# A change to a kernel

A Trainium2 kernel in Tile. Each change is traced through the code before it is run; then its result is given, and at the end why.

## The inputs

From the reference program:

~~~python
D_MODEL = 1024
BATCH = 1
SEQ = 1024
DEPTH = 1
GRID_W = 64
CTX_LEN = 256
N_HEADS = 8
QK_NOPE_DIM = 64
QK_ROPE_DIM = 32
V_HEAD_DIM = 64
Q_LORA_RANK = 256
KV_LORA_RANK = 128
ATTN_WIDTH = N_HEADS * V_HEAD_DIM
MLA_IN_WIDTH = Q_LORA_RANK + KV_LORA_RANK + QK_ROPE_DIM
ROPE_BASE = 10000.0
SOFTMAX_SCALE = (QK_NOPE_DIM + QK_ROPE_DIM) ** -0.5
Q_BLOCK = 128
SSM_WIDTH = D_MODEL - ATTN_WIDTH
SSM_GROUP = 16
N_SSM_GROUPS = SSM_WIDTH // SSM_GROUP
SSM_STATE = 64
DT_MIN = 0.001
DT_MAX = 0.1
IN_PROJ_WIDTH = MLA_IN_WIDTH + SSM_WIDTH
MIX_WIDTH = ATTN_WIDTH + SSM_WIDTH
N_EXPERT_GROUPS = 4
EXPERTS_PER_GROUP = 8
N_EXPERTS = N_EXPERT_GROUPS * EXPERTS_PER_GROUP
EXPERT_TOP_K = 2
D_FF_EXPERT = 256
ALPHA = (2 * DEPTH) ** 0.25
BETA = (8 * DEPTH) ** -0.25
EPS = 1e-6
kernel_name = "hymba_mla_s5_hmoe_deepnorm_dit"
_first_inputs = setup_inputs
_narrow_inputs = setup_inputs
~~~

The reference program's inputs, by name, type and shape:

~~~text
x: float32 [1, 1024, 1024]
c: float32 [1, 1024]
ctx: float32 [1, 256, 1024]
c_ctx: float32 [1024]
w_ada: float32 [1, 1024, 6144]
b_ada: float32 [1, 6144]
w_in: float32 [1, 1024, 928]
q_norm_g: float32 [1, 256]
kv_norm_g: float32 [1, 128]
w_uq: float32 [1, 256, 768]
w_ukv: float32 [1, 128, 1024]
ssm_a_re: float32 [1, 2, 32, 64]
ssm_a_im: float32 [1, 2, 32, 64]
ssm_log_dt: float32 [1, 2, 32]
ssm_b_re: float32 [1, 2, 32, 64, 16]
ssm_b_im: float32 [1, 2, 32, 64, 16]
ssm_c_re: float32 [1, 2, 32, 16, 64]
ssm_c_im: float32 [1, 2, 32, 16, 64]
ssm_d: float32 [1, 512]
w_glu: float32 [1, 512, 512]
b_glu: float32 [1, 512]
gn_attn_g: float32 [1, 512]
gn_ssm_g: float32 [1, 512]
w_o: float32 [1, 1024, 1024]
ln1_g: float32 [1, 1024]
ln1_b: float32 [1, 1024]
w_router_group: float32 [1, 1024, 4]
b_router_group: float32 [1, 4]
w_router_expert: float32 [1, 1024, 32]
b_router_expert: float32 [1, 32]
w_exp_gate: float32 [1, 32, 1024, 256]
w_exp_up: float32 [1, 32, 1024, 256]
w_exp_down: float32 [1, 32, 256, 1024]
ln2_g: float32 [1, 1024]
ln2_b: float32 [1, 1024]
~~~

## The kernel

This version passes the check below. Parts that the changes do not touch are left out, as marked.

~~~python
import math
from contextlib import ExitStack
import numpy as np
import concourse.bass as bass
import concourse.tile as tile
from concourse import mybir
F32 = mybir.dt.float32
F32R = mybir.dt.float32r
BF = mybir.dt.bfloat16
I32 = mybir.dt.int32
AF = mybir.ActivationFunctionType
OP = mybir.AluOpType
AX = mybir.AxisListType
D = 1024
NT = 1024
NC = 256
H = 8
NOPE, ROPE, VD = 64, 32, 64
G, P, HG = 32, 64, 16
T = 8
NE = 32
FF = 256
ALPHA = 2.0 ** 0.25
EPS = 1e-6
SCALE = (NOPE + ROPE) ** -0.5
GRID_W = 64
AGE = 6
SLOT, LIVE = 32, 1 << 40
NZR = 4096
RES1, RESA, RESB, RESC = 4, 8, 8, 1
NPA, NRS = 9, 6
RG = ((0, 4), (4, 8))
NZ5 = 24 * 1024
NQ = 4
NV = 33
class Mem:
    def __init__(self, base, n):
        self.base, self.n = base, n
        self.tensors, self.live, self.names = {}, {}, {}
        self.t = 1
        self.at = np.zeros(n // 32, np.int64)
    def alloc(self, n, name="", end=False):
        m = (n + 31) // 32
        w = np.lib.stride_tricks.sliding_window_view(self.at, m).max(1)
        ok = np.flatnonzero(w < LIVE)
        if not len(ok):
            raise MemoryError(f"{name} {n}: live " + str(sorted((s, self.names[s], v) for s, v in self.live.items())))
        if end:
            s = ok[-1]
        else:
            c = ok[ok % SLOT == 0] if m % SLOT == 0 else ok[[not self._breaks(i, m) for i in ok]]
            if m % SLOT:
                c = c[w[c] <= self.t - AGE]
            c = c if len(c) else ok
            s = c[np.argmin(w[c])]
        self.at[s:s + m] = LIVE
        s = int(s) * 32
        self.live[s] = m * 32
        self.names[s] = name
        return s
    def _breaks(self, i, m):
        return any((self.at[k * SLOT:(k + 1) * SLOT] < LIVE).all() for k in range(i // SLOT, (i + m - 1) // SLOT + 1)
                   if (k + 1) * SLOT <= len(self.at))
    def tensor(self, nc, s, n, dt):
        k = (self.base + 4 * s, n, dt)
        if k not in self.tensors:
            self.tensors[k] = nc.alloc_sbuf_tensor_at(f"m{k[0]}_{n}_{'r' if dt is F32R else 'f'}", [128, n], dt,
                                                      offset=k[0])
        return self.tensors[k][:]
    def zone(self, n, name="", end=False):
        s = self.alloc(n, name, end)
        z = Mem(self.base + 4 * s, n)
        z.tensors, z.s = self.tensors, s
        return z
    def drop(self, z):
        assert not z.live, z.names
        self.free(z.s)
    def room(self):
        k = len(self.at) // SLOT
        return int((self.at[:k * SLOT].reshape(k, SLOT).max(1) < LIVE).sum())
    def free(self, s):
        self.t += 1
        n = self.live.pop(s)
        self.at[s // 32:(s + n) // 32] = self.t
class Buf:
    def __init__(self, nc, mem, shape, name="", end=False):
        self.nc, self.mem, self.shape = nc, mem, shape
        self.n = int(np.prod(shape))
        self.s = mem.alloc(self.n, name, end)
    def _view(self, dt):
        v = self.mem.tensor(self.nc, self.s, self.n, dt)
        if len(self.shape) > 1:
            names = "abcdef"[:len(self.shape)]
            v = v.rearrange(f"p ({' '.join(names)}) -> p {' '.join(names)}",
                            **{c: k for c, k in zip(names[1:], self.shape[1:])})
        return v
    @property
    def f(self):
        return self._view(F32)
    @property
    def r(self):
        return self._view(F32R)
    @property
    def g(self):
        return self._view(F32R).bitcast(F32)
    def free(self):
        self.mem.free(self.s)
def layout(x, c, ctx, c_ctx, w_ada, b_ada, w_in, q_norm_g, kv_norm_g, w_uq, w_ukv,
           ssm_a_re, ssm_a_im, ssm_log_dt, ssm_b_re, ssm_b_im, ssm_c_re, ssm_c_im, ssm_d,
# ... lines 110 to 143 left out
    def dp(v):
        v = np.asarray(v)[0]
        return v.transpose(0, 2, 1).reshape(128, G)
    ld = np.broadcast_to(np.asarray(ssm_log_dt)[0][:, None, :], (2, P, G)).reshape(128, G)
    a["s5p"] = np.stack([dp(ssm_a_re), dp(ssm_a_im), ld], 1)
    br, bi = (np.asarray(v)[0].transpose(0, 2, 1, 3).reshape(128, G, HG) for v in (ssm_b_re, ssm_b_im))
    cr, ci = (np.asarray(v)[0].transpose(0, 3, 1, 2).reshape(128, G, HG) for v in (ssm_c_re, ssm_c_im))
    a["s5b"] = np.stack([br, bi, cr, ci], 1)
    dd = np.zeros((4, 32, 8), f)
    dd[:, :HG] = np.asarray(ssm_d)[0].reshape(8, 4, HG).transpose(1, 2, 0)
    ga = np.asarray(gn_attn_g)[0].reshape(H, VD).T
    a["cols"] = np.concatenate([
# ... lines 156 to 159 left out
        np.asarray(kv_norm_g)[0].reshape(1, 128).T,
        dd.reshape(128, 8)], 1)
    a["wglu"] = np.asarray(w_glu)[0].reshape(4, 128, 512)
    a["wo"] = np.asarray(w_o)[0].reshape(8, 128, D)
    a["lnv"] = np.stack([np.asarray(v)[0] for v in (ln1_g, ln1_b, ln2_g, ln2_b)])
    a["wr"] = np.concatenate([np.asarray(w_router_group)[0], np.asarray(w_router_expert)[0]], 1).reshape(8, 128, 36)
    a["br"] = np.concatenate([np.asarray(b_router_group)[0], np.asarray(b_router_expert)[0]])[None]
    gu = np.concatenate([np.asarray(w_exp_gate)[0], np.asarray(w_exp_up)[0]], -1)
# ... lines 168 to 173 left out
    a["cst"] = np.concatenate([
# ... lines 175 to 179 left out
        pi[:, None]], 1)
    return {k: np.ascontiguousarray(v, dtype=f) for k, v in a.items()}
def body(ctx, tc, a, out, dump=None, stop=99):
    nc = tc.nc
    V, A, Gp, PE, SP = nc.vector, nc.scalar, nc.gpsimd, nc.tensor, nc.sync
    ctx.enter_context(tc.manual_schedule(engines={mybir.EngineType.SP}))
    base = (nc.sbuf_base + 127) // 128 * 128
    NW = (nc.sbuf_usable_end - base) // 512 * 128
    nc.alloc_sbuf_tensor("arena", [128, NW + (base - nc.sbuf_base + 3) // 4], F32)
    pp = ctx.enter_context(tc.tile_pool(name="pp", bufs=1, space=bass.MemoryType.PSUM))
    dr = ctx.enter_context(tc.tile_pool(name="dr", bufs=1, space=bass.MemoryType.DRAM))
    mem = Mem(base, NW)
    ps = pp.tile([128, 8, 512], F32, name="ps")
    def buf(*shape, name="", end=False, zone=None):
        return Buf(nc, zone or mem, shape, name, end)
    if dump is None:
        def dump(*_):
            pass
    class Ring:
        def __init__(self, items):
            self.items, self.i = items, -1
        def __call__(self):
            self.i += 1
            return self.items[self.i % len(self.items)]
    def cp(o, i, scale=1.0):
        A.activation(o, i, AF.Copy, scale=scale)
    def tt(o, x, y, op, e=None):
        (e or V).tensor_tensor(o, x, y, op=op)
    def split(lo_r, raw, hi_r, hi_f):
        cp(hi_r, raw)
        tt(lo_r, raw, hi_f, OP.subtract)
    def mm3(o, lh, ll, rh, rl, start, stop_):
        PE.matmul(o, lh, rh, start=start, stop=False)
        PE.matmul(o, lh, rl, start=False, stop=False)
        PE.matmul(o, ll, rh, start=False, stop=stop_)
    cst = buf(128 * 3 + 16 + 32 + 1, name="cst", end=True)
    SP.dma_start(cst.f, a["cst"])
    ident, tri, slot, i16, e32, pidx = (cst.f[:, 0:128], cst.f[:, 128:256], cst.f[:, 256:384],
                                        cst.f[:, 384:400], cst.f[:, 400:432], cst.f[:, 432:433])
    cols = buf(27, name="cols", end=True)
# ... lines 220 to 226 left out
    V.memset(ones.f, 1.0)
    def powmh(o, i):
        Gp.tensor_tensor(o, i, mhalf.to_broadcast(list(i.shape)), op=OP.pow)
    Ud = dr.tile([T, 512, 192], F32, name="Ud")
    Kd = dr.tile([HG, G, 240], F32, name="Kd")
    Rd = dr.tile([128, G, 2, 128], F32, name="Rd")
    Gd = dr.tile([T, 512, 128], F32, name="Gd")
    Wid = dr.tile([128, G, 2, 128], F32, name="Wid")
    Hd = dr.tile([NT, D], F32, name="Hd")
    Yd = dr.tile([2 * NT, D], F32, name="Yd")
    class later_on:
        def __init__(self, n):
            self.n = n
        def __enter__(self):
            self.p = tc.cur_priority
            tc.cur_priority = self.p + self.n
        def __exit__(self, *_):
            tc.cur_priority = self.p
    a8 = rS = None
    z5 = mem.zone(NZ5, "z5")
    def s5_setup():
        nonlocal a8, rS
# ... lines 249 to 262 left out
        V.tensor_scalar(kk, kk, 12582912.0, None, op0=OP.subtract)
# ... lines 264 to 267 left out
        A.activation(co, ang, AF.Sin, scale=0.5)
# ... lines 269 to 288 left out
        def cmul(o, x, y, n):
            yr, yi = (y[:, i][:, None, :].to_broadcast([128, n, G]) for i in range(2))
            w = buf(n, G, name="cm", zone=z5)
            for ri, (p, q, op) in enumerate(((yr, yi, OP.subtract), (yi, yr, OP.add))):
                tt(o[:, :, ri], x[:, :, 0], p, OP.mult)
                tt(w.f, x[:, :, 1], q, OP.mult)
                tt(o[:, :, ri], o[:, :, ri], w.f, op)
            w.free()
# ... lines 297 to 323 left out
        st = []
        def put(n):
            for _ in range(n):
                d, w = st.pop(0)
                SP.dma_start(d, w.f if len(w.shape) == 3 else w.f[:, :, :, 0:8].rearrange("p g r j h -> p g r (j h)"))
                w.free()
        Ke = buf(8, 15, HG, name="Ke", zone=z5)
        V.memset(ps[:, 4, 0:480], 0.0)
        for gc in range(8):
# ... lines 333 to 355 left out
            R = buf(4, 2, 9, HG, name="R", zone=z5)
# ... lines 357 to 425 left out
    def load_win(q):
        for kk in range(2):
            win[q, kk] = lo, hi = buf(4, 256, name="win_lo"), buf(4, 256, name="win_hi")
            SP.dma_start(lo.f, a["win"][q, :, 4 * kk:4 * kk + 4])
    def split_win(q):
        for kk in range(2):
            lo, hi = win[q, kk]
            split(lo.r, lo.f, hi.r, hi.g)
    rope = buf(NT, name="rope", end=True)
    wr = buf(8, 36, name="wr", end=True)
    brt = buf(36, name="br", end=True)
    blocks = [("cT", 0, 256, 1), ("xT", 0, 512, 0), ("xT", 512, 512, 0)]
    xb = {}
    def load_x(i, k0=0, k1=8):
        nm, o, n, st = blocks[i]
        m = 1024 // n
        for k in range(k0, k1, m):
            xl, xh = buf(m, n, name="x_lo"), buf(m, n, name="x_hi")
            SP.dma_start(xl.f, a[nm][:, k:k + m, o:o + n])
            for z in range(m):
                xb[i, k + z] = (xl, xh, z)
    def split_x(i, ks):
        nm, o, n, st = blocks[i]
        for k in ks:
            xl, xh, z = xb[i, k]
            V.tensor_scalar(xl.f[:, z], xl.f[:, z], scx.f[:, k, st:st + 1], shx.f[:, k, st:st + 1],
                            op0=OP.mult, op1=OP.add)
            if z == 1024 // n - 1:
                split(xl.r, xl.f, xh.r, xh.g)
    def rms_rows(psb, n, width):
        t, r, w = (buf(n, name="rms") for _ in range(3))
        V.tensor_scalar(t.f, psb, 1.0 / width, EPS, op0=OP.mult, op1=OP.add)
        A.activation(r.f, t.f, AF.Sqrt)
        V.reciprocal(r.f, r.f)
        tt(w.f, r.f, r.f, OP.mult)
        tt(w.f, w.f, t.f, OP.mult)
        V.tensor_scalar(w.f, w.f, -0.5, 1.5, op0=OP.mult, op1=OP.add)
        tt(r.f, r.f, w.f, OP.mult)
        t.free(), w.free()
        return r
    def accum(i, ft, b, ks):
        n = blocks[i][2]
        for k in ks:
            wl, wh = win[ft // 2, k // 4]
            xl, xh, z = xb[i, k]
            s = slice(ft % 2 * 128, ft % 2 * 128 + 128)
            mm3(ps[:, b, :n], wh.r[:, k % 4, s], wl.r[:, k % 4, s], xh.r[:, z], xl.r[:, z], k == 0, k == 7)
    sqs = []
    def finish(i, ft, b):
        nm, o, n, st = blocks[i]
# ... lines 476 to 541 left out
    for w_ in wa.items:
# ... lines 543 to 549 left out
    for ks in (range(0, 4), range(4, 8)):
# ... lines 551 to 561 left out
    for _ in s5:
# ... lines 563 to 575 left out
    def free_x(i):
        for k in range(8):
            if xb[i, k][2] == 0:
                xb[i, k][0].free(), xb[i, k][1].free()
# ... lines 580 to 593 left out
    for ks in (range(0, 4), range(4, 8)):
        for ft in range(4):
            accum(2, ft, bs[ft], ks)
    for ft in range(8):
# ... lines 598 to 607 left out
        if ft == 3:
            U = buf(G, 192, name="U", end=True)
# ... lines 610 to 623 left out
    def Wn(n):
        return Wc.f[:, n] if n < 32 else Wl.f[:, n - 32]
# ... lines 626 to 664 left out
    NK = (NT + NC) // 128
# ... lines 666 to 668 left out
    def ck(o, n):
        lo, hi = ckn[o // 512]
        return hi.r[:, o % 512:o % 512 + n], lo.r[:, o % 512:o % 512 + n]
# ... lines 672 to 675 left out
    NB = 2
# ... lines 677 to 694 left out
        for hf in range(2):
# ... lines 696 to 709 left out
        for hf in range(2):
# ... lines 711 to 748 left out
    def ada():
        for g in (1, 2):
            for k in range(8):
                w = buf(2048, name="wada")
                SP.dma_start(w.f, a["wada"][k][:, g * 2048:(g + 1) * 2048])
                yield
                for j in range(4):
                    PE.matmul(ps[32 * j:32 * j + 32, 7, :], cs.f[:, k, :], w.f[:, j * 512:(j + 1) * 512],
                              start=k == 0, stop=k == 7)
                w.free()
            tt(mod.f[:, g], ps[:, 7, :], bada.f[:, g], OP.add)
    aux = ada()
    last = []
    def attend(h, filler):
# ... lines 763 to 768 left out
        def pv_(kt, p):
            for hf in range(2):
                PE.matmul(ps[hf * 64:hf * 64 + 64, bo, :], v.f[:, kt, hs], p.f[:, hf * 512:hf * 512 + 512],
                          start=kt == 0, stop=kt == NK - 1)
# ... lines 773 to 799 left out
        for _ in filler:
            pass
        bs = ring2()[0]
        for hf in range(2):
# ... lines 804 to 813 left out
        last[:] = [V.tensor_tensor(sqa.f, sqa.f, t.f, op=OP.add).ins]
        rows = slice((h % 2) * 64, (h % 2) * 64 + 64)
        for hf in range(2):
            w_ = A.activation(attn[h // 2].f[rows, hf * 512:hf * 512 + 512], o.f[hf * 64:hf * 64 + 64], AF.Identity,
                              scale=ga_c[hf * 64:hf * 64 + 64, h:h + 1])
        last.append(w_.ins)
        for w_ in (r, o, t, x, xh):
            w_.free()
    for _ in prep(0):
        pass
    for h in range(H - 1):
        attend(h, prep(h + 1))
    cs.free(), bada.free()
    for w_ in [kh[0], kl[0], wkv_l, wkv_h] + wuq_l + wuq_h + [w_ for q in ckn + cqn[0] + cqn[1] for w_ in q]:
        w_.free()
    def readout():
        last_v, last_a = last
        M, U = buf(G, 128, name="M"), buf(G, 128, name="U")
# ... lines 832 to 835 left out
        def wout(gq):
            Wo.append(buf(4, 2, 128, name="Wout"))
            SP.dma_start(Wo[gq].f, Rd[:, 4 * gq:4 * gq + 4])
        wout(0)
        wout(1)
        yield
        for gq in range(8):
            gs = slice(4 * gq, 4 * gq + 4)
            Xa, y = buf(2, 4, 128, name="Xa"), buf(4, 128, name="y")
            with tc.issue_after(last_v):
                V.tensor_copy(Xa.f[0:64, :, :, 1:], Wl.f[0:64, 0:127, :, gs].rearrange("p n r g -> p r g n"))
            with tc.issue_after(last_a):
                cp(Xa.f[64:128, :, :, 0:127], Wl.f[64:128, 0:127, :, gs][:, ::-1].rearrange("p n r g -> p r g n"))
            V.tensor_copy(Xa.f[0:64, :, :, 0], xc.f[0:64, :, gs])
            V.tensor_copy(Xa.f[64:128, :, :, 127], xc.f[64:128, :, gs])
            yield
            b = ring2()[0]
            for gl in range(4):
                o = ps[:, b, gl * 128:(gl + 1) * 128]
                PE.matmul(o, M.f[:, 4 * gq + gl], U.f[:, 4 * gq + gl], start=True, stop=False)
                PE.matmul(o, Wo[gq].f[:, gl, 0], Xa.f[:, 0, gl], start=False, stop=False)
                PE.matmul(o, Wo[gq].f[:, gl, 1], Xa.f[:, 1, gl], start=False, stop=True)
            cp(y.f, ps[:, b, :].rearrange("p (g n) -> p g n", g=4))
            Xa.free(), Wo[gq].free()
            if gq < 6:
# ... lines 861 to 865 left out
            if gq % 2:
                g32.append(buf(NT, name="g"))
                SP.dma_start(g32[-1].f.rearrange("p (t c) -> p t c", t=T),
                             Gd[:, gq // 2 * 128:gq // 2 * 128 + 128].rearrange("t f c -> f t c"))
            yield
        for w_ in (M, U, Wl):
            w_.free()
    g32, wgl, wgh = [], [], []
    attend(H - 1, readout())
    for w_ in [kh[1], kl[1], rope, identr, v]:
# ... lines 876 to 878 left out
    if stop <= 3:
        return
    for k in range(4):
        wgl.append(buf(512, name="wglu_l")), wgh.append(buf(512, name="wglu_h"))
        SP.dma_start(wgl[k].f, a["wglu"][k])
        split(wgl[k].r, wgl[k].f, wgh[k].r, wgh[k].g)
    sqs = buf(NT, name="sqs")
    gl_, gh = [], []
    for k in range(4):
        A.activation(g32[k].f, g32[k].f, AF.Gelu_apprx_tanh)
        gl_.append(buf(NT, name="g_lo")), gh.append(buf(NT, name="g_hi"))
        cp(gh[k].r, g32[k].f)
        tt(gl_[k].r, g32[k].f, gh[k].g, OP.subtract)
    for ft in range(4):
        b0, b1 = rS(), rS()
        sg = buf(NT, name="sg")
        for hf, b in ((0, b0), (1, b1)):
            cs_ = slice(hf * 512, hf * 512 + 512)
            for k in range(4):
                w_ = slice(ft * 128, (ft + 1) * 128)
                mm3(ps[:, b, :], wgh[k].r[:, w_], wgl[k].r[:, w_], gh[k].r[:, cs_], gl_[k].r[:, cs_], k == 0, k == 3)
            A.activation(sg.f[:, cs_], ps[:, b, :], AF.Sigmoid, bias=bg_c[:, ft:ft + 1])
        tt(g32[ft].f, g32[ft].f, sg.f, OP.mult)
        sg.free()
        sq = sqs if ft == 0 else buf(NT, name="sq")
        A.activation(sq.f, g32[ft].f, AF.Square)
        if ft:
            tt(sqs.f, sqs.f, sq.f, OP.add, Gp)
            sq.free()
        V.tensor_scalar(g32[ft].f, g32[ft].f, gs_c[:, ft:ft + 1], None, op0=OP.mult)
    for w_ in gl_ + gh + wgl + wgh:
        w_.free()
    if stop <= 4:
        return
    def bcast(row, g, e=None):
        r = buf(NT, name="bc")
        d = ring2()
        for hf in range(2):
            j = 2 * row + hf
            PE.matmul(ps[:, d[hf], :], sel.f[:, j], mod.f[:, g], start=True, stop=True)
        V.tensor_copy(r.f, ps[:, d[0]:d[0] + 2, :].rearrange("p a n -> p (a n)"))
        return r
    sel = buf(4, 128, name="sel")
    V.memset(sel.f, 0.0)
# ... lines 923 to 937 left out
    V.scalar_tensor_tensor(sc_f.f, sc_f.f, 1.0, l1g, op0=OP.add, op1=OP.mult)
    V.tensor_scalar(l1g, l1g, ALPHA, None, op0=OP.mult)
    V.tensor_scalar(l1b, l1b, ALPHA, None, op0=OP.mult)
# ... lines 941 to 943 left out
    for w_, o in ((G2, gT), (B2, bT)):
        d = ring2()
        for k in range(8):
            PE.transpose(ps[:, d[k // 4], k % 4 * 128:k % 4 * 128 + 128], w_[:, k * 128:k * 128 + 128], ident)
        cp(o.f.rearrange("p k n -> p (k n)"), ps[:, d[0]:d[0] + 2, :].rearrange("p a n -> p (a n)"))
    wsum = buf(36, name="wsum", end=True)
    b = rS()
    for k in range(8):
        PE.matmul(ps[:, b, 0:36], bT.f[:, k], wr.f[:, k], start=k == 0, stop=k == 7)
    tt(brt.f, brt.f, ps[:, b, 0:36], OP.add)
    tt(wr.f, wr.f, gT.f[:, :, 0:36], OP.mult)
    b = rS()
    for k in range(8):
        PE.matmul(ps[:, b, 0:36], ones.f, wr.f[:, k], start=k == 0, stop=k == 7)
    V.tensor_copy(wsum.f, ps[:, b, 0:36])
    gT.free(), bT.free()
    wol, woh = [], []
    for k in range(8):
        lo, hi = buf(D, name="wo_l"), buf(D, name="wo_h")
        SP.dma_start(lo.f, a["wo"][k])
        tt(lo.f, lo.f, g_a.f, OP.mult, Gp if k % 4 == 3 else V)
        split(lo.r, lo.f, hi.r, hi.g)
        wol.append(lo), woh.append(hi)
    g_a.free()
    rst = buf(2, 8, name="rst")
    b, b2 = rS(), rS()
    for i in range(8):
        r0 = 64 * (i // 4)
        PE.matmul(ps[:, b if i < 4 else b2, i:i + 1], sqa.f[r0:r0 + 64, (i % 4) * 128:(i % 4) * 128 + 128],
                  ones.f[r0:r0 + 64, 0:1], start=True, stop=True)
    V.tensor_scalar(rst.f[:, 0, 0:4], ps[:, b, 0:4], 1.0 / 512, EPS, op0=OP.mult, op1=OP.add)
    V.tensor_scalar(rst.f[:, 0, 4:8], ps[:, b2, 4:8], 1.0 / 512, EPS, op0=OP.mult, op1=OP.add)
    b = rS()
    for i in range(8):
        PE.matmul(ps[:, b, i:i + 1], sqs.f[:, i * 128:i * 128 + 128], ones.f[:, 0:1], start=True, stop=True)
    V.tensor_scalar(rst.f[:, 1], ps[:, b, 0:8], 1.0 / 512, EPS, op0=OP.mult, op1=OP.add)
    for i in range(2):
        powmh(rst.f[:, i], rst.f[:, i])
    sqa.free(), sqs.free()
    ah = [buf(NT, name="a_hi") for _ in range(4)]
    for j in range(4):
        split(attn[j].r, attn[j].f, ah[j].r, ah[j].g)
    xa = []
    rD = Ring([(0, 1), (2, 3), (4, 5), (6, 7)])
    for i in range(8):
        ts_ = slice(i * 128, i * 128 + 128)
        xa.append(buf(NT, name="xa"))
        SP.dma_start(xa[i].f, a["xn"][:, i])
        cp(xa[i].f, xa[i].f, scale=ALPHA)
        d = rD()
        for hf in range(2):
            ns = slice(hf * 512, hf * 512 + 512)
            for k in range(4):
                mm3(ps[:, d[hf], :], ah[k].r[:, ts_], attn[k].r[:, ts_], woh[k].r[:, ns], wol[k].r[:, ns],
                    k == 0, k == 3)
        V.scalar_tensor_tensor(xa[i].f, ps[:, d[0]:d[0] + 2, :].rearrange("p a n -> p (a n)"), rst.f[:, 0, i:i + 1],
                               xa[i].f, op0=OP.mult, op1=OP.add)
    for w_ in ah + attn + wol[:4] + woh[:4]:
        w_.free()
    shi = [buf(NT, name="s_hi") for _ in range(4)]
    for j in range(4):
        split(g32[j].r, g32[j].f, shi[j].r, shi[j].g)
    NX, NXS = 16, 1
    n_it = NE + NXS
    f2 = "p a b -> p (a b)"
    class Item:
        def __init__(self):
            self.lo, self.hi = [], [None] * 6
    def piece(it, w, q, e=SP):
        it.lo.append(buf(NT, name="w_lo"))
        e.dma_start(it.lo[q].f, w[:, q * NT:(q + 1) * NT])
    its, todo = {}, [(j, q) for j in range(n_it) for q in range(6)]
    def pump(reserve, must=-1, n=99, e=SP):
        while todo:
            j, q = todo[0]
            if j > must and (mem.room() <= reserve or n <= 0):
                break
            todo.pop(0)
            n -= 1
            if not q:
                it = its.setdefault(j, Item())
                it.w = a["wx"][j] if j < NE else None
                if j >= NE:
                    er = e.value_load(Ed[0:1, j - NE:j - NE + 1], min_val=0, max_val=NE - 1)
                    it.w = a["wx"][bass.ds(er, 1)].rearrange("o p f -> (o p) f")
            piece(its[j], its[j].w, q, e)
    def wsplit(it, qs, e=None):
        for q in qs:
            it.hi[q] = buf(NT, name="w_hi")
            cp(it.hi[q].r, it.lo[q].f)
            tt(it.lo[q].r, it.lo[q].f, it.hi[q].g, OP.subtract, e)
    NI = NE + NX
    zr = mem.zone(NZR, "zr", end=True)
    lasting = []
    def rbuf(*shape):
        w = buf(*shape, name="rt", zone=zr)
        lasting.append(w)
        return w
    def bc(ap, *shape):
        return ap.to_broadcast([128, *shape])
    def bf(w, *shape):
        n = int(np.prod(shape))
        v = w.mem.tensor(nc, w.s, w.n, F32).bitcast(BF)[:, 0:n]
        names = "abcd"[:len(shape)]
        return v.rearrange(f"p ({' '.join(names)}) -> p {' '.join(names)}", **dict(zip(names[1:], shape[1:])))
    L = rbuf(8, 36)
    oh, rk = buf(2, 8, NE, name="oh", end=True), rbuf(2, 8)
    w3 = rbuf(5, 8)
    w3b = bf(w3, 5, 2, 8)
    Ab = bf(rbuf(8, NE // 2), 8, NE)
    trib, onesb, slotb = (bf(rbuf(64), 128) for _ in range(3))
    V.tensor_copy(trib, tri)
    V.tensor_copy(onesb, ones.f)
    V.tensor_copy(slotb, slot)
    V.tensor_scalar(w3b[:, 0].rearrange(f2), bc(pidx, 16), 1.0, None, op0=OP.add)
    V.tensor_copy(w3b[:, 1].rearrange(f2), e32[:, 0:16])
    e64 = rbuf(8)
    V.tensor_scalar(e64.f, e32[:, 0:8], 64.0, None, op0=OP.add)
    Rr = Ring([rbuf(64) for _ in range(4)])
    Bv = buf(16, 5, NE // 2, name="Bv", end=True)
    Bvb = bf(Bv, 16, 5, NE)
    bS = 7
    def route(i0, i1):
        n = i1 - i0
        T_ = slice(i0, i1)
        tr = []
        def tmp(*shape):
            w = buf(*shape, name="rt", zone=zr)
            tr.append(w)
            return w.f
        def first_max(x, m_, m, o):
            k, ix = tmp(n, m_), tmp(n)
            V.reduce_max(m, x, axis=AX.X)
            yield
            tt(k, x, bc(m[:, :, None], n, m_), OP.is_equal)
            yield
            V.scalar_tensor_tensor(k, k, -64.0, bc(e64.f[:, None, 0:m_], n, m_), op0=OP.mult, op1=OP.add)
            yield
            V.tensor_reduce(ix, k, axis=AX.X, op=OP.min)
            yield
            tt(o, bc(e32[:, None, 0:m_], n, m_), bc(ix[:, :, None], n, m_), OP.is_equal)
            yield
# ... lines 1086 to 1106 left out
        V.reduce_sum(gw, ex, axis=AX.X)
# ... lines 1108 to 1110 left out
        for i in range(i0, i1):
            o = ps[:, 6, (i - i0) * NE:(i - i0 + 1) * NE]
            PE.matmul(o, trib, Ab[:, i], start=True, stop=i == 0)
            for k in range(i):
                PE.matmul(o, onesb, Ab[:, k], start=False, stop=k == i - 1)
        V.tensor_scalar(den, x2, 1.0, None, op0=OP.add)
        yield
# ... lines 1118 to 1139 left out
        for i in range(i0, i1):
            for c_ in range(2):
                Rb = bf(Rr(), 128)
                V.tensor_scalar(Rb, slotb, rk.f[:, c_, i:i + 1], None, op0=OP.is_equal)
                PE.matmul(ps[:, bS, 0:5 * NE], Rb, Bvb[:, 8 * c_ + i].rearrange(f2),
                          start=i == 0 and c_ == 0, stop=i == 7 and c_ == 1)
            yield
        for w in tr:
            w.free()
    gate, idx, dst = (buf(NI, name="slots", end=True) for _ in range(3))
    def slots(b, n, o):
        S, big, fi, fd = (buf(*s_, name="rt", zone=zr) for s_ in ((5, n), (n,), (n,), (n,)))
        P_ = ps[:, b, 0:5 * n].rearrange("p (a b) -> p a b", a=5)
        V.tensor_copy(S.f, P_)
        V.scalar_tensor_tensor(fd.f, S.f[:, 1], 128.0, S.f[:, 0], op0=OP.mult, op1=OP.add)
        V.tensor_scalar(big.f, S.f[:, 0], 0.0, 1.0e6, op0=OP.is_equal, op1=OP.mult)
        V.tensor_scalar(fi.f, fd.f, 1025.0, -1024.0, op0=OP.is_ge, op1=OP.mult)
        V.scalar_tensor_tensor(fd.f, fd.f, -1.0, big.f, op0=OP.add, op1=OP.add)
        tt(idx.f[:, o:o + n].bitcast(I32), fi.f, fd.f, OP.add)
        V.tensor_copy(dst.f[:, o:o + n].bitcast(I32), fd.f)
        tt(gate.f[:, o:o + n], S.f[:, 2], S.f[:, 3], OP.add)
        tt(gate.f[:, o:o + n], gate.f[:, o:o + n], S.f[:, 4], OP.add)
        for w in (S, big, fi, fd):
            w.free()
    Td = dr.tile([128, 3, NX], I32, name="Td")
    Ed = dr.tile([1, NX], I32, name="Ed")
    nx = buf(1, name="nx", end=True)
    def overflow():
        tr = []
        def tmp(*shape):
            w = buf(*shape, name="rt", zone=zr)
            tr.append(w)
            return w.f
        cnt, ext, jj = tmp(NE), tmp(NE), tmp(2, 8)
        for i in range(8):
# ... lines 1175 to 1200 left out
        V.reduce_sum(q_, pm, axis=AX.X)
        tt(q_, q_, jj, OP.add)
        V.tensor_scalar(jj, jj, 0.0, None, op0=OP.is_gt)
# ... lines 1204 to 1206 left out
        ohx, Bx = (buf(*s_, name="rt", zone=zr) for s_ in ((16, NX // 2), (16, 5, NX // 2)))
        tr.append(ohx), tr.append(Bx)
        ohxb, Bxb = bf(ohx, 16, NX), bf(Bx, 16, 5, NX)
        tt(ohxb, bc(q_.rearrange(f2)[:, :, None], 16, NX), bc(e32[:, None, 0:NX], 16, NX), OP.is_equal)
        for k in range(5):
            tt(Bxb[:, :, k], ohxb, bc(w3b[:, k].rearrange(f2)[:, :, None], 16, NX), OP.mult)
            if k % 2:
                yield
        for i in range(0, 16, 4):
            for k in range(i, i + 4):
                V.tensor_scalar(bf(Rr(), 128), slotb, rkx.rearrange(f2)[:, k:k + 1], None, op0=OP.is_equal)
            yield
            for k in range(i, i + 4):
                PE.matmul(ps[:, bS, 0:5 * NX], bf(Rr.items[(Rr.i + 1 + k) % 4], 128), Bxb[:, k].rearrange(f2),
                          start=k == 0, stop=k == 15)
        yield
        slots(bS, NX, NE)
        yield
        ci, exf, exe = tmp(NX, NE), tmp(NX), tmp(NX)
        tt(ci, bc(inc[:, None, :], NX, NE), bc(e32[:, 0:NX, None], NX, NE), OP.is_le)
        yield
        V.reduce_sum(exf, ci, axis=AX.X)
        V.tensor_scalar(exe.bitcast(I32), exf, float(NE - 1), None, op0=OP.min)
        V.tensor_scalar(nx.f.bitcast(I32), inc[:, NE - 1:NE], -float(NXS), 0.0, op0=OP.add, op1=OP.max)
        yield
        yield
        for k, w_ in enumerate((idx, dst, gate)):
            SP.dma_start(Td[:, k], w_.f[:, NE:].bitcast(I32))
        SP.dma_start(Ed, exe[0:1].bitcast(I32))
        for w in tr + lasting:
            w.free()
        mem.drop(zr)
        oh.free(), Bv.free()
    ze = mem.zone(1280, "ze", end=True)
    hg = []
    rAU, rY, rD = Ring([2, 3]), Ring([4, 5]), Ring([(0, 1), (2, 3)])
    def mm(i):
        ts_ = slice(i * 128, i * 128 + 128)
        d = rD()
        for hf in range(2):
            ns = slice(hf * 512, hf * 512 + 512)
            for k in range(4):
                mm3(ps[:, d[hf], :], shi[k].r[:, ts_], g32[k].r[:, ts_], woh[4 + k].r[:, ns], wol[4 + k].r[:, ns],
                    k == 0, k == 3)
        return d
    def evac(i, d):
        V.scalar_tensor_tensor(xa[i].f, ps[:, d[0]:d[0] + 2, :].rearrange("p a n -> p (a n)"), rst.f[:, 1, i:i + 1],
                               xa[i].f, op0=OP.mult, op1=OP.add)
    def turn(i):
        hT = buf(8, 128, name="hT")
        for z in range(2):
            for k in range(4 * z, 4 * z + 4):
                PE.transpose(ps[:, 4 + z, k % 4 * 128:k % 4 * 128 + 128], xa[i].f[:, k * 128:k * 128 + 128], ident)
            cp(hT.f[:, 4 * z:4 * z + 4].rearrange("p k n -> p (k n)"), ps[:, 4 + z, :])
        return hT
    def logits(i, hT):
        for k in range(8):
            PE.matmul(ps[:, 6, 0:36], hT.f[:, k], wr.f[:, k], start=k == 0, stop=k == 7)
        hT.free()
    def stats(x, between=()):
        st = buf(4, 6, name="bn", zone=ze)
        for q in range(2):
            V.bn_stats(st.f[:, q], x[:, q * 512:q * 512 + 512])
        V.bn_aggr(st.f[:, 2, 0:2], st.f[:, 0:2].rearrange("p a b -> p (a b)"))
        V.tensor_scalar(st.f[:, 2, 1:2], st.f[:, 2, 1:2], EPS, None, op0=OP.add)
        powmh(st.f[:, 2, 2:3], st.f[:, 2, 1:2])
        for f in between:
            f()
        V.scalar_tensor_tensor(st.f[:, 3, 0:1], st.f[:, 2, 0:1], -1.0, st.f[:, 2, 2:3], op0=OP.mult, op1=OP.mult)
        return st, st.f[:, 2, 2:3], st.f[:, 3, 0:1]
    def take(i):
        _, rs, nm = sts_[i]
        V.scalar_tensor_tensor(L.f[:, i], ps[:, 6, 0:36], rs, brt.f, op0=OP.mult, op1=OP.add)
        V.scalar_tensor_tensor(L.f[:, i], wsum.f, nm, L.f[:, i], op0=OP.mult, op1=OP.add)
    def rows_out(i):
        st, rs, nm = sts_[i]
        h = buf(NT, name="h")
        A.activation(xa[i].f, xa[i].f, AF.Identity, scale=rs, bias=nm)
        tt(h.f, xa[i].f, G2, OP.mult)
        tt(h.f, h.f, B2, OP.add)
        SP.dma_start(Hd[i * 128:i * 128 + 128], h.f)
        if i == 0:
            dump("h0", h.f, (128, NT))
        h.free(), st.free()
    def residual(i):
        tt(xa[i].f, xa[i].f, A1, OP.mult, Gp)
        tt(xa[i].f, xa[i].f, C1, OP.add, Gp)
    def rows(j):
        it = its.setdefault(j, Item())
        it.ds, it.gt = dst.f[:, j:j + 1].bitcast(I32), gate.f[:, j:j + 1]
        gather(it, idx.f[:, j:j + 1].bitcast(I32))
    def gather(it, ix):
        it.h = rG()
        Gp.indirect_dma_start(out=it.h.f, out_offset=None, in_=Hd,
                              in_offset=bass.IndirectOffsetOnAxis(ap=ix, axis=0),
                              bounds_check=NT - 1, oob_is_err=False)
    def h_t(it):
        it.hh, it.hl = [], []
        for z in range(2):
            for k in range(4):
                PE.transpose(ps[:, z, k * 128:(k + 1) * 128], it.h.f[:, (4 * z + k) * 128:(4 * z + k + 1) * 128], ident)
        for z in range(2):
            hh, hl = buf(4, 128, name="hT_h", zone=zt), buf(4, 128, name="hT_l", zone=zt)
            cp(hh.r.rearrange(f2), ps[:, z])
            tt(hl.r.rearrange(f2), ps[:, z], hh.g.rearrange(f2), OP.subtract)
            it.hh.append(hh), it.hl.append(hl)
    def gate_up(it):
        b = rAU()
        for k in range(8):
            z, c_ = k // 4, k % 4
            w_ = slice(k % 2 * 512, k % 2 * 512 + 512)
            mm3(ps[:, b, :], it.hh[z].r[:, c_], it.hl[z].r[:, c_], it.hi[k // 2].r[:, w_], it.lo[k // 2].r[:, w_],
                k == 0, k == 7)
        it.b = b
        for w_ in it.hh + it.hl + it.lo[:4] + it.hi[:4]:
            w_.free()
    def act(it):
        s_, it.z = buf(FF, name="silu", zone=ze), buf(FF, name="z", zone=ze)
        A.activation(s_.f, ps[:, it.b, 0:FF], AF.Silu)
        V.scalar_tensor_tensor(it.z.f, ps[:, it.b, FF:], it.gt, s_.f, op0=OP.mult, op1=OP.mult)
        s_.free()
    def z_t(it):
        for k in range(2):
            PE.transpose(ps[:, 6, k * 128:(k + 1) * 128], it.z.f[:, k * 128:(k + 1) * 128], ident)
        it.z.free()
        it.zh, it.zl = buf(2, 128, name="zh", zone=ze), buf(2, 128, name="zl", zone=ze)
        cp(it.zh.r.rearrange(f2), ps[:, 6, 0:256])
        tt(it.zl.r.rearrange(f2), ps[:, 6, 0:256], it.zh.g.rearrange(f2), OP.subtract)
    def down(it):
        it.by = []
        for hf in range(2):
            ns = slice(hf * 512, hf * 512 + 512)
            b = rY()
            for k in range(2):
                mm3(ps[:, b, :], it.zh.r[:, k], it.zl.r[:, k], it.hi[4 + k].r[:, ns], it.lo[4 + k].r[:, ns],
                    k == 0, k == 1)
            it.by.append(b)
        for w_ in [it.zh, it.zl] + it.lo[4:] + it.hi[4:]:
            w_.free()
    def store(it):
        y = buf(NT, name="y")
        for hf in range(2):
            ns = slice(hf * 512, hf * 512 + 512)
            tt(y.f[:, ns], ps[:, it.by[hf], :], g_f.f[:, ns], OP.mult)
        st = Gp.indirect_dma_start(out=Yd, out_offset=bass.IndirectOffsetOnAxis(ap=it.ds, axis=0), in_=y.f,
                                   in_offset=None, bounds_check=2 * NT - 1, oob_is_err=False)
        y.free()
        for o_ in sts:
            tc.declare_no_dep(st.ins, o_.ins, reason="rows of other assignments")
        sts.append(st)
    sts, sts_ = [], {}
    def steps(g, n=1):
        for _ in range(n):
            next(g, None)
    with tc.manual_schedule():
        pump(RES1)
        dd, hTs = {}, {}
        ra = route(*RG[0])
        for s in range(9):
            if s < 8:
                dd[s] = mm(s)
            if s == 7:
                for w_ in shi + g32 + wol[4:] + woh[4:] + [rst]:
                    w_.free()
                pump(0, n=NPA)
                zt = mem.zone(2048, "zt", end=True)
                hg.extend(buf(NT, name="hg") for _ in range(2))
                rG = Ring(hg)
                for w_ in hg:
                    Gp.memset(w_.f, 0.0)
            if s > 0:
                i = s - 1
                evac(i, dd[i])
                hTs[i] = turn(i)
                if s > 1 and s < 8:
                    logits(i - 1, hTs[i - 1])
                fill = []
                if s > 1:
                    fill.append(lambda: take(i - 1))
                sts_[i] = stats(xa[i].f, fill if s < 8 else ())
                if s == 8:
                    logits(7, hTs[7])
                    take(7)
                elif s > 1:
                    rows_out(i - 1)
                if s == 7:
                    logits(6, hTs[6])
                    take(6)
                if i >= RG[0][1]:
                    steps(ra, NRS)
                if s == 8:
                    wsplit(its[0], range(4), Gp)
        for _ in ra:
            pass
        rb = route(*RG[1])
        steps(rb, 5)
        rows_out(6)
        steps(rb, 5)
        rows_out(7)
        for _ in rb:
            pass
        slots(bS, NE, 0)
        sc_f.free(), sh_f.free()
        rows(0)
        rows(1)
        pump(RESA, 0)
        wsplit(its[0], [q for q in range(4) if its[0].hi[q] is None])
        h_t(its[0])
        ov = overflow()
        for j in range(n_it + 1):
            it, nx_, pv = its.get(j), its.get(j + 1), its.get(j - 1)
            if it:
                gate_up(it)
            pump(RESB, j + 2)
            if j + 2 < n_it:
                rows(j + 2)
            if nx_:
                wsplit(nx_, range(0, 3))
            if it:
                act(it)
            if nx_:
                h_t(nx_)
            if pv:
                down(pv)
            if nx_:
                wsplit(nx_, range(3, 4))
            if it:
                wsplit(it, range(4, 6))
                z_t(it)
            if pv:
                store(pv)
            if 2 <= j < 10:
                residual(j - 2)
            if j >= 2:
                steps(ov)
            pump(RESC)
        for _ in ov:
            pass
    for w_ in lnv:
        w_.free()
# ... lines 1447 to 1450 left out
    xi = buf(4, name="xi")
    with tc.For_i(0, nreg, 1) as i:
        er = SP.value_load(Ed[0:1, bass.ds(i + NXS, 1)], min_val=0, max_val=NE - 1)
        SP.dma_start(xi.f[:, 0:3].bitcast(I32), Td[:, :, bass.ds(i + NXS, 1)].rearrange("p a b -> p (a b)"))
        it = Item()
        for q in range(6):
            piece(it, a["wx"][bass.ds(er, 1)].rearrange("o p f -> (o p) f"), q)
        it.ds, it.gt = xi.f[:, 1:2].bitcast(I32), xi.f[:, 2:3]
        gather(it, xi.f[:, 0:1].bitcast(I32))
        h_t(it)
        wsplit(it, range(6))
        gate_up(it)
        act(it)
        z_t(it)
        down(it)
        store(it)
    xi.free()
    for w_ in hg:
        w_.free()
    ys = []
    for i in range(8):
        y = buf(NT, name="y0"), buf(NT, name="y1")
        for k in range(2):
            SP.dma_start(y[k].f, Yd[k * NT + i * 128:k * NT + i * 128 + 128])
        ys.append(y)
    for i in range(8):
        y0, y1 = ys[i]
        x = xa[i]
        tt(y0.f, y0.f, y1.f, OP.add, Gp)
        tt(x.f, x.f, y0.f, OP.add)
        st, rs, nm = stats(x.f)
        A.activation(x.f, x.f, AF.Identity, scale=rs, bias=nm)
        tt(x.f, x.f, ln2[0].f, OP.mult)
        tt(x.f, x.f, ln2[1].f, OP.add, Gp if i % 2 else V)
        SP.dma_start(out[:, i], x.f)
_INS = ["x", "c", "ctx", "c_ctx", "w_ada", "b_ada", "w_in", "q_norm_g", "kv_norm_g", "w_uq", "w_ukv",
        "ssm_a_re", "ssm_a_im", "ssm_log_dt", "ssm_b_re", "ssm_b_im", "ssm_c_re", "ssm_c_im", "ssm_d",
        "w_glu", "b_glu", "gn_attn_g", "gn_ssm_g", "w_o", "ln1_g", "ln1_b",
        "w_router_group", "b_router_group", "w_router_expert", "b_router_expert",
        "w_exp_gate", "w_exp_up", "w_exp_down", "ln2_g", "ln2_b"]
def kernel(**inputs):
    import concourse.bacc as bacc
    from concourse.bass_utils import run_bass_kernel_spmd
    arrays = layout(**{n: inputs[n] for n in _INS})
    nc = bacc.Bacc("TRN2", target_bir_lowering=False, num_devices=1)
    a = {n: nc.dram_tensor("in_" + n, v.shape, F32, kind="ExternalInput").ap() for n, v in arrays.items()}
    out = nc.dram_tensor("out_0", (128, T, D), F32, kind="ExternalOutput").ap()
    with tile.TileContext(nc) as tc, ExitStack() as ctx:
        body(ctx, tc, a, out)
    r = run_bass_kernel_spmd(nc, [{"in_" + n: v for n, v in arrays.items()}], core_ids=[0])
    return r.results[0]["out_0"].reshape(1, NT, D)
~~~

## The check

Each version is built for the chip and then run in the instruction-level simulator with its race detector on. The run must end, and the outputs must be finite and agree with the reference within bounds. A version can fail by a data race, a semaphore race, a deadlock, NaN or inf, wrong values, a read of memory that it has not written, or a refusal by the build. The simulator fills memory that was never written with NaN and refuses most reads of bytes that still belong to an earlier tile. Tile gives a tile its slot at its first write; tiles of one tag take their slots in the order in which the code first writes them, while other ready work may be reordered; a deadlock over slots is found when the kernel is built.

## Change 1, to the kernel above

~~~diff
--- before.py
+++ after.py
@@ -28,7 +28,7 @@
 SLOT, LIVE = 32, 1 << 40
 NZR = 4096
 RES1, RESA, RESB, RESC = 4, 8, 8, 1
-NPA, NRS = 9, 6
+NPA, NRS = 9, 8
 RG = ((0, 4), (4, 8))
 NZ5 = 24 * 1024
 NQ = 4
@@ -1032,6 +1032,14 @@
             it.hi[q] = buf(NT, name="w_hi")
             cp(it.hi[q].r, it.lo[q].f)
             tt(it.lo[q].r, it.lo[q].f, it.hi[q].g, OP.subtract, e)
+    def psplit(it, q):
+        it.hi[q] = buf(NT, name="w_hi")
+        cp(it.hi[q].r, it.lo[q].f)
+        for hf in range(2):
+            ns = slice(hf * 512, hf * 512 + 512)
+            PE.matmul(ps[:, hf, :], ident, it.lo[q].f[:, ns], start=True, stop=False)
+            PE.matmul(ps[:, hf, :], nident.r, it.hi[q].r[:, ns], start=False, stop=True)
+        cp(it.lo[q].r, ps[:, 0:2, :].rearrange("p a n -> p (a n)"))
     NI = NE + NX
     zr = mem.zone(NZR, "zr", end=True)
     lasting = []
@@ -1237,57 +1245,60 @@
             w.free()
         mem.drop(zr)
         oh.free(), Bv.free()
-    ze = mem.zone(1280, "ze", end=True)
+    ze = mem.zone(1280 + 8 * 32, "ze", end=True)
+    scr = buf(NT // 2, name="scr", end=True).f.bitcast(BF)
+    nident = buf(128, name="nident", end=True)
+    cp(nident.r, ident, scale=-1.0)
     hg = []
     rAU, rY, rD = Ring([2, 3]), Ring([4, 5]), Ring([(0, 1), (2, 3)])
-    def mm(i):
+    def mm(i, hf):
         ts_ = slice(i * 128, i * 128 + 128)
-        d = rD()
-        for hf in range(2):
-            ns = slice(hf * 512, hf * 512 + 512)
-            for k in range(4):
-                mm3(ps[:, d[hf], :], shi[k].r[:, ts_], g32[k].r[:, ts_], woh[4 + k].r[:, ns], wol[4 + k].r[:, ns],
-                    k == 0, k == 3)
-        return d
-    def evac(i, d):
-        V.scalar_tensor_tensor(xa[i].f, ps[:, d[0]:d[0] + 2, :].rearrange("p a n -> p (a n)"), rst.f[:, 1, i:i + 1],
-                               xa[i].f, op0=OP.mult, op1=OP.add)
-    def turn(i):
-        hT = buf(8, 128, name="hT")
-        for z in range(2):
-            for k in range(4 * z, 4 * z + 4):
-                PE.transpose(ps[:, 4 + z, k % 4 * 128:k % 4 * 128 + 128], xa[i].f[:, k * 128:k * 128 + 128], ident)
-            cp(hT.f[:, 4 * z:4 * z + 4].rearrange("p k n -> p (k n)"), ps[:, 4 + z, :])
-        return hT
-    def logits(i, hT):
-        for k in range(8):
-            PE.matmul(ps[:, 6, 0:36], hT.f[:, k], wr.f[:, k], start=k == 0, stop=k == 7)
-        hT.free()
-    def stats(x, between=()):
-        st = buf(4, 6, name="bn", zone=ze)
-        for q in range(2):
-            V.bn_stats(st.f[:, q], x[:, q * 512:q * 512 + 512])
-        V.bn_aggr(st.f[:, 2, 0:2], st.f[:, 0:2].rearrange("p a b -> p (a b)"))
-        V.tensor_scalar(st.f[:, 2, 1:2], st.f[:, 2, 1:2], EPS, None, op0=OP.add)
-        powmh(st.f[:, 2, 2:3], st.f[:, 2, 1:2])
-        for f in between:
-            f()
-        V.scalar_tensor_tensor(st.f[:, 3, 0:1], st.f[:, 2, 0:1], -1.0, st.f[:, 2, 2:3], op0=OP.mult, op1=OP.mult)
-        return st, st.f[:, 2, 2:3], st.f[:, 3, 0:1]
+        ns = slice(hf * 512, hf * 512 + 512)
+        if not hf:
+            dd[i] = rD()
+        for k in range(4):
+            mm3(ps[:, dd[i][hf], :], shi[k].r[:, ts_], g32[k].r[:, ts_], woh[4 + k].r[:, ns], wol[4 + k].r[:, ns],
+                k == 0, k == 3)
+    def evac(i, hf):
+        if not hf:
+            st_[i] = buf(8, name="st", zone=ze)
+        x = xa[i].f[:, hf * 512:hf * 512 + 512]
+        V.scalar_tensor_tensor(x, ps[:, dd[i][hf], :], rst.f[:, 1, i:i + 1], x, op0=OP.mult, op1=OP.add,
+                               accum_out=st_[i].f[:, hf:hf + 1])
+    def turn(i, z):
+        if not z:
+            hTs[i] = buf(8, 128, name="hT")
+        for k in range(4 * z, 4 * z + 4):
+            PE.transpose(ps[:, 4 + z, k % 4 * 128:k % 4 * 128 + 128], xa[i].f[:, k * 128:k * 128 + 128], ident)
+        cp(hTs[i].f[:, 4 * z:4 * z + 4].rearrange("p k n -> p (k n)"), ps[:, 4 + z, :])
+    def logits(i, ks=range(8)):
+        for k in ks:
+            PE.matmul(ps[:, 6, 0:36], hTs[i].f[:, k], wr.f[:, k], start=k == 0, stop=k == 7)
+        if 7 in ks:
+            hTs[i].free()
+    def mean(i):
+        m = st_[i].f
+        V.tensor_scalar(m[:, 2:3], m[:, 0:1], m[:, 1:2], -1.0 / D, op0=OP.add, op1=OP.mult)
+        A.activation(scr, xa[i].f, AF.Square, bias=m[:, 2:3], accum_out=m[:, 3:4])
+    def dev(i):
+        m = st_[i].f
+        V.tensor_scalar(m[:, 4:5], m[:, 3:4], 1.0 / D, EPS, op0=OP.mult, op1=OP.add)
+        powmh(m[:, 5:6], m[:, 4:5])
     def take(i):
-        _, rs, nm = sts_[i]
-        V.scalar_tensor_tensor(L.f[:, i], ps[:, 6, 0:36], rs, brt.f, op0=OP.mult, op1=OP.add)
-        V.scalar_tensor_tensor(L.f[:, i], wsum.f, nm, L.f[:, i], op0=OP.mult, op1=OP.add)
+        m = st_[i].f
+        tt(m[:, 6:7], m[:, 2:3], m[:, 5:6], OP.mult)
+        V.scalar_tensor_tensor(L.f[:, i], ps[:, 6, 0:36], m[:, 5:6], brt.f, op0=OP.mult, op1=OP.add)
+        V.scalar_tensor_tensor(L.f[:, i], wsum.f, m[:, 6:7], L.f[:, i], op0=OP.mult, op1=OP.add)
     def rows_out(i):
-        st, rs, nm = sts_[i]
+        m = st_[i].f
         h = buf(NT, name="h")
-        A.activation(xa[i].f, xa[i].f, AF.Identity, scale=rs, bias=nm)
+        A.activation(xa[i].f, xa[i].f, AF.Identity, scale=m[:, 5:6], bias=m[:, 6:7])
         tt(h.f, xa[i].f, G2, OP.mult)
         tt(h.f, h.f, B2, OP.add)
         SP.dma_start(Hd[i * 128:i * 128 + 128], h.f)
         if i == 0:
             dump("h0", h.f, (128, NT))
-        h.free(), st.free()
+        h.free(), st_[i].free()
     def residual(i):
         tt(xa[i].f, xa[i].f, A1, OP.mult, Gp)
         tt(xa[i].f, xa[i].f, C1, OP.add, Gp)
@@ -1354,57 +1365,61 @@
         for o_ in sts:
             tc.declare_no_dep(st.ins, o_.ins, reason="rows of other assignments")
         sts.append(st)
-    sts, sts_ = [], {}
+    sts, st_, dd, hTs = [], {}, {}, {}
     def steps(g, n=1):
         for _ in range(n):
             next(g, None)
     with tc.manual_schedule():
         pump(RES1)
-        dd, hTs = {}, {}
         ra = route(*RG[0])
-        for s in range(9):
-            if s < 8:
-                dd[s] = mm(s)
-            if s == 7:
-                for w_ in shi + g32 + wol[4:] + woh[4:] + [rst]:
-                    w_.free()
-                pump(0, n=NPA)
-                zt = mem.zone(2048, "zt", end=True)
-                hg.extend(buf(NT, name="hg") for _ in range(2))
-                rG = Ring(hg)
-                for w_ in hg:
-                    Gp.memset(w_.f, 0.0)
-            if s > 0:
-                i = s - 1
-                evac(i, dd[i])
-                hTs[i] = turn(i)
-                if s > 1 and s < 8:
-                    logits(i - 1, hTs[i - 1])
-                fill = []
-                if s > 1:
-                    fill.append(lambda: take(i - 1))
-                sts_[i] = stats(xa[i].f, fill if s < 8 else ())
-                if s == 8:
-                    logits(7, hTs[7])
-                    take(7)
-                elif s > 1:
-                    rows_out(i - 1)
-                if s == 7:
-                    logits(6, hTs[6])
-                    take(6)
+        for s in range(8):
+            mm(s, 0)
+            i = s - 1
+            if s:
+                evac(i, 1)
+                mean(i)
+                turn(i, 0)
+                turn(i, 1)
+                if i > 0:
+                    logits(i - 1)
                 if i >= RG[0][1]:
                     steps(ra, NRS)
-                if s == 8:
-                    wsplit(its[0], range(4), Gp)
-        for _ in ra:
-            pass
+                dev(i)
+                if i > 1:
+                    rows_out(i - 2)
+            mm(s, 1)
+            evac(s, 0)
+            if i > 0:
+                take(i - 1)
+                if i > RG[0][1]:
+                    steps(ra, NRS)
+        for w_ in shi + g32 + wol[4:] + woh[4:] + [rst]:
+            w_.free()
+        zt = mem.zone(2048, "zt", end=True)
+        hg.extend(buf(NT, name="hg") for _ in range(2))
+        rG = Ring(hg)
+        for w_ in hg:
+            Gp.memset(w_.f, 0.0)
+        pump(0, n=NPA)
+        logits(6)
+        turn(7, 0)
+        evac(7, 1)
+        turn(7, 1)
+        mean(7)
+        take(6)
+        rows_out(5)
+        logits(7)
+        dev(7)
+        rows_out(6)
+        steps(ra, 99)
+        take(7)
         rb = route(*RG[1])
-        steps(rb, 5)
-        rows_out(6)
-        steps(rb, 5)
-        rows_out(7)
-        for _ in rb:
-            pass
+        for q in range(4):
+            steps(rb, 6)
+            if q == 1:
+                rows_out(7)
+            psplit(its[0], q)
+        steps(rb, 99)
         slots(bS, NE, 0)
         sc_f.free(), sh_f.free()
         rows(0)
@@ -1478,8 +1493,14 @@
         x = xa[i]
         tt(y0.f, y0.f, y1.f, OP.add, Gp)
         tt(x.f, x.f, y0.f, OP.add)
-        st, rs, nm = stats(x.f)
-        A.activation(x.f, x.f, AF.Identity, scale=rs, bias=nm)
+        st = buf(4, 6, name="bn")
+        for q in range(2):
+            V.bn_stats(st.f[:, q], x.f[:, q * 512:q * 512 + 512])
+        V.bn_aggr(st.f[:, 2, 0:2], st.f[:, 0:2].rearrange("p a b -> p (a b)"))
+        V.tensor_scalar(st.f[:, 2, 1:2], st.f[:, 2, 1:2], EPS, None, op0=OP.add)
+        powmh(st.f[:, 2, 2:3], st.f[:, 2, 1:2])
+        V.scalar_tensor_tensor(st.f[:, 3, 0:1], st.f[:, 2, 0:1], -1.0, st.f[:, 2, 2:3], op0=OP.mult, op1=OP.mult)
+        A.activation(x.f, x.f, AF.Identity, scale=st.f[:, 2, 2:3], bias=st.f[:, 3, 0:1])
         tt(x.f, x.f, ln2[0].f, OP.mult)
         tt(x.f, x.f, ln2[1].f, OP.add, Gp if i % 2 else V)
         SP.dma_start(out[:, i], x.f)
~~~

### Trace

1. Diff, in order. `NRS` goes from 6 to 8. `psplit` is new: it writes `w_hi`, banks 0 and 1, and `lo`. `ze` grows by 256 words. `scr` (512 words, viewed as 1024 bf16) and `nident` (128 words) are new. `mm`, `evac` and `turn` are cut into halves. `logits` reads `hTs[i]`. `stats` becomes `mean` and `dev`, with `st_[i]` of 8 words. `take` and `rows_out` read columns 5 and 6. The loop over `s` is reordered, with a new tail and a new `rb` interleave. The final layer norm inlines the old `stats`.

2. `mm` and `evac`. At s=0, `mm(0,0)` sets `dd[0]=(0,1)` and fills bank 0; `mm(0,1)` fills bank 1; `evac(0,0)` reads bank 0 and allocates `st_[0]`. At s=1, `mm(1,0)` fills bank 2, then `evac(0,1)` reads bank 1. At s=2, `mm(2,0)` returns to bank 0, already read. At s=7, `dd[7]=(2,3)`; `evac(7,1)` follows the loop. Each half keeps `k == 0, k == 3` in its own bank, so no group's start clears the other's bits.

3. Is the new mean right? `evac` writes the two half sums to columns 0 and 1. `mean` forms (c0+c1)·(-1/D), so column 2 is minus the mean. `Square` with that bias sums the squared deviations into column 3 over all 1024 elements. `dev` divides by D, adds EPS and takes the power into column 5. `take` writes -mean·rs to column 6. The accumulator sums the results, as the Trainium skill's ScalarE table page describes; `scr` is only a discarded output. The algebra agrees with the old rows.

4. Who writes column 6 before `rows_out`? At s=3, i=2, `rows_out(0)` runs; `take(0)` ran at s=2. At s=7, `rows_out(4)` runs and `take(4)` ran at s=6. `take(5)` precedes `rows_out(5)`, `take(6)` precedes `rows_out(6)`, and `take(7)` precedes `rows_out(7)`. `xa` is scaled only after its transposes. This suspicion closes.

5. `ze` holds 1536 words, 48 units of 32. Each `st` takes one unit, at most three live at once. The added 896 words are 3.5 KiB in total; a sum for the arena cannot be formed, as allocations are left out.

6. `psplit`. `wx` pieces are loaded into `lo.f` by `piece`. `cp` rounds into `hi.r`. Bank 0 or 1 receives ident·lo with start, then nident.r·hi.r, giving lo - hi; the copy puts it in `lo.r`. `nident` is written by `cp(nident.r, ident, scale=-1.0)` before first use. Banks 0 and 1 were last used by `mm(6)`, evacuated at s=6 and s=7. Output is 512 fp32, one bank. All operands are legal for TensorE, and the subtraction is what `wsplit` computed. The later `wsplit(its[0], [...])` finds an empty list.

7. Now the router. In the old loop at s=5, i=4: `logits(3)`, then `stats` ran `take(3)` through `fill`, and only then `steps(ra, NRS)`. So `L.f[:, 0:4]` was complete before route's first step. Does the new order keep that?

8. New takes by hand. s=2, i=1: `take(0)`. s=3: `take(1)`. s=4, i=3: `take(2)`, with no steps, since 3 >= 4 is false. s=5, i=4: `evac(4,1)`, `mean(4)`, the two `turn` halves, `logits(3)`, then `if i >= RG[0][1]: steps(ra, NRS)` is true with 8 steps. Only afterwards come `dev(4)`, `rows_out(2)`, `mm(5,1)`, `evac(5,0)` and `take(3)`. The eight first steps of `route(0, 4)` are thus issued with `L.f[:, 3]` not yet written under that name.

9. Could those eight steps avoid tile 3? `ra = route(*RG[0])` has n=4 and `T_ = slice(0, 4)`. Route's first reads of L are in left-out lines. The printed facts are that `first_max(x, ...)` begins with `V.reduce_max(m, x, axis=AX.X)` and has five yields per call, that its shapes cover all n tiles, and that the router logits reach route through `L`. Eight steps therefore plausibly cover the first maximum and the start of what follows. Those results for tile 3 are computed once and not redone after `take(3)`.

10. Does a dependency repair it? The read precedes the write in program order, so tracking makes `take(3)` wait for the read, not the reverse. No race arises; the read takes the older bytes.

11. What are those bytes? `L` is an `rbuf` in `zr`, a zone of the arena placed at the end of free space, where earlier phases have freed buffers. Fixed-offset views are reused without clearing, so stale finite fp32 numbers are the likely content. NaN would need a place never written by any phase. The maximum and group choice for the 128 tokens of tile 3 would then come from unrelated numbers.

12. Second place: bank 6. `logits` writes `ps[:, 6, 0:36]`, and route's count matmuls write `ps[:, 6, (i - i0) * NE:...]` with `start=True`. The old order put each `take` before the steps. Now steps 1 to 8, 9 to 16 and 25 to 32 fall between `logits(3)`, `logits(4)`, `logits(5)` and their takes, and `steps(ra, 99)` falls between `logits(7)` and `take(7)`. By then 8+16+16 = 40 steps have run. Whether the count matmuls land in such a window depends on yields left out, so this stays only possible. If they did, `take` would read counts in place of logits, as the PSUM page says a first matmul overwrites its outputs: again finite and wrong.

13. The tail otherwise holds: `turn(7,0)` reads only the half of `xa[7]` evacuated at s=7, and `turn(7,1)` follows `evac(7,1)`. `take(7)` precedes `rb`. The final norm writes `st` before each read.

14. Ranking: the early route steps before `take(3)` come first and occur on every schedule, provided route's opening reads L as its structure indicates. The bank 6 overlap is second. Both give finite errors without an ordering fault. The forecast is wrong values, with some doubt from the hidden opening of route.

Verdict before the run: it gives wrong values (chance of passing: 13 in 100).

### Result

The version read memory that it had not written, or went out of bounds.

~~~text
RuntimeError: Attempt to read data for sbuf tensor m188544_288_f_4726 (id: 280) accessed memory that's potentially conflicting with
  - m188544_1024_r_368 (line 67, 
~~~

## Trying a fix

Step 8's fault: 288 is `L`'s 8 × 36 words; the conflicting `m188544_1024_r_368`, at the same offset, is the earlier tile. The message is cut there. `take(3)` must precede route's first step. Step 12's bank 6 overlap likely threatens later takes; separate columns close it.

~~~diff
--- before.py
+++ after.py
@@ -1274,5 +1274,5 @@
     def logits(i, ks=range(8)):
         for k in ks:
-            PE.matmul(ps[:, 6, 0:36], hTs[i].f[:, k], wr.f[:, k], start=k == 0, stop=k == 7)
+            PE.matmul(ps[:, 6, 384:420], hTs[i].f[:, k], wr.f[:, k], start=k == 0, stop=k == 7)
         if 7 in ks:
             hTs[i].free()
@@ -1288,5 +1288,5 @@
         m = st_[i].f
         tt(m[:, 6:7], m[:, 2:3], m[:, 5:6], OP.mult)
-        V.scalar_tensor_tensor(L.f[:, i], ps[:, 6, 0:36], m[:, 5:6], brt.f, op0=OP.mult, op1=OP.add)
+        V.scalar_tensor_tensor(L.f[:, i], ps[:, 6, 384:420], m[:, 5:6], brt.f, op0=OP.mult, op1=OP.add)
         V.scalar_tensor_tensor(L.f[:, i], wsum.f, m[:, 6:7], L.f[:, i], op0=OP.mult, op1=OP.add)
     def rows_out(i):
@@ -1383,5 +1383,5 @@
                 if i > 0:
                     logits(i - 1)
-                if i >= RG[0][1]:
+                if i > RG[0][1]:
                     steps(ra, NRS)
                 dev(i)
@@ -1392,5 +1392,5 @@
             if i > 0:
                 take(i - 1)
-                if i > RG[0][1]:
+                if i >= RG[0][1]:
                     steps(ra, NRS)
         for w_ in shi + g32 + wol[4:] + woh[4:] + [rst]:
~~~

At s=5 the eight steps now follow `take(3)`; the total stays 8 + 16 + 16 = 40. Logits in columns 384 to 419 miss the counts in 0 to 127, and each group is issued whole, so cleared bits cost no sum. No arena allocation moves. The remaining risk is a hidden route line using those columns, or a fault in `psplit` or the accumulated statistics that the stopped run had not reached. Chance of passing: 82 in 100.

The patched version passed the check.

The pass confirms that the refused read is gone and that the four hunks together give right values; the patched version was not run on a chip. The size alone does not single out `L`, as `wr` is also 8 × 36 words; but the two order hunks move the steps past a write of `L` and no write of `wr`, and the column hunks touch only PSUM, so the pass points to `L`. The two order hunks cure the fault and keep all 40 steps, giving up only the interleave ahead of `take(3)`. The move to columns 384 to 419 guards against a clash guessed from left-out lines of `route`; its need is not proven.

## Why change 1 failed

The check states the deciding rule: the simulator refuses most reads of bytes that still belong to an earlier tile. `take` is the only printed writer of `L`, one row per tile. Before the change, `take(3)` ran through `fill` inside `stats`, ahead of the first `steps(ra, NRS)`. Nothing printed redoes the early steps for tile 3, so a chip would likely route its 128 tokens from stale bytes: harm, though not run.

The trace in hindsight. Steps 8 and 9 hold and decide the case, with the reading of `L` in step 9 resting on left-out lines. The last clause of step 10, "the read takes the older bytes", does not hold in this simulator, which refuses such a read. Step 11 built on it, with stale finite numbers as the likely content, and step 14 turned that into wrong values. The forecast assumed that the run would get as far as comparing outputs.

The second suspicion, in step 12, is bank 6. In the patched version, steps 9 to 16 and 25 to 32 still fall between `logits(4)`, `logits(5)` and their takes, and `steps(ra, 99)` still precedes `take(7)`. The logits now stand in columns that the printed count matmuls do not write, so the pass does not tell whether the old columns would have clashed. The failing run stopped at the refused read and does not tell either.

To carry over. When steps of a generator are moved among row-wise writes of a reused arena buffer, check at each trip that issues them that every row which those steps read is already written. If one is not and its bytes still belong to an earlier tile, expect this checker to refuse the read before any value is compared.
